# A change to a kernel

A Trainium2 kernel in Tile. Each change is traced through the code before it is run; then its result is given, and at the end why.

## The inputs

From the reference program:

~~~python
D_MODEL = 1024
BATCH = 1
SEQ = 1024
DEPTH = 2
N_MIXERS = 2
N_LRU_LAYERS = (DEPTH + N_MIXERS - 1) // N_MIXERS
N_RWKV_LAYERS = DEPTH // N_MIXERS
D_RNN = 1280
LRU_BLOCKS = 10
LRU_BLOCK = D_RNN // LRU_BLOCKS
CONV_WIDTH = 4
LRU_C = 8.0
LRU_MIN_RAD = 0.9
LRU_MAX_RAD = 0.999
RW_HEAD = 64
RW_HEADS = D_MODEL // RW_HEAD
LORA_DECAY = 64
LORA_AAA = 64
LORA_MV = 32
LORA_GATE = 160
N_SHIFT_MIX = 6
RW_GN_EPS = 64e-5
D_FF = ((8 * D_MODEL // 3 + 255) // 256) * 256
D_PLE = 256
RMS_EPS = 1e-6
kernel_name = "hawk_rwkv7_interleaved_trunk"
_first_inputs = setup_inputs
_narrow_inputs = setup_inputs
~~~

The reference program's inputs, by name, type and shape:

~~~text
x: float32 [1, 1024, 1024]
p: float32 [2, 1, 1024, 256]
norm_mix: float32 [2, 1024]
norm_ffn: float32 [2, 1024]
norm_ple: float32 [2, 1024]
norm_final: float32 [1024]
lru_w_in: float32 [1, 1024, 2560]
lru_b_in: float32 [1, 2560]
lru_conv_w: float32 [1, 4, 1280]
lru_conv_b: float32 [1, 1280]
lru_w_gate_a: float32 [1, 10, 128, 128]
lru_b_gate_a: float32 [1, 1280]
lru_w_gate_x: float32 [1, 10, 128, 128]
lru_b_gate_x: float32 [1, 1280]
lru_lambda: float32 [1, 1280]
lru_w_out: float32 [1, 1280, 1024]
lru_b_out: float32 [1, 1024]
rw_mu: float32 [1, 6, 1024]
rw_w_rkv: float32 [1, 3, 1024, 1024]
rw_w_o: float32 [1, 1024, 1024]
rw_w0: float32 [1, 1024]
rw_w1: float32 [1, 1024, 64]
rw_w2: float32 [1, 64, 1024]
rw_a0: float32 [1, 1024]
rw_a1: float32 [1, 1024, 64]
rw_a2: float32 [1, 64, 1024]
rw_v0: float32 [0, 1024]
rw_v1: float32 [0, 1024, 32]
rw_v2: float32 [0, 32, 1024]
rw_g1: float32 [1, 1024, 160]
rw_g2: float32 [1, 160, 1024]
rw_k_k: float32 [1, 1024]
rw_k_a: float32 [1, 1024]
rw_r_k: float32 [1, 16, 64]
rw_ln_w: float32 [1, 1024]
rw_ln_b: float32 [1, 1024]
ffn_w_in: float32 [2, 1024, 5632]
ffn_w_out: float32 [2, 2816, 1024]
ple_w_proj: float32 [2, 256, 1024]
ple_w_gate: float32 [2, 1024, 1024]
~~~

## The kernel

This version passes the check below. Parts that the changes do not touch are left out, as marked.

~~~python
import math
from contextlib import ExitStack, nullcontext
import concourse.bass as bass
import concourse.tile as tile
from concourse import mybir
from concourse._compat import with_exitstack
F32 = mybir.dt.float32
F32R = mybir.dt.float32r
AF = mybir.ActivationFunctionType
ALU = mybir.AluOpType
PSUM = bass.MemoryType.PSUM
T = 1024
TH = 512
D = 1024
KD = 8
NR = 10
NF = 22
EPS = 1e-6
GN_EPS = 64e-5
NC = TH // 64
# ... lines 21 to 47 left out
class Kern:
    def __init__(self, ctx, tc, A):
        self.tc, self.nc, self.A = tc, tc.nc, A
        nc = self.nc
        def pool(name, **kw):
            return ctx.enter_context(tc.tile_pool(name=name, bufs=1, **kw))
# ... lines 54 to 56 left out
        self.rp = pool("rp")
        self.xp = pool("xp")
        self.tp = pool("tp")
        self.hp = pool("hp")
        self.pp = pool("pp", space=PSUM)
        self.ep = self.pe = None
# ... lines 63 to 68 left out
        self.items = []
        self.rn = [None, None]
# ... lines 71 to 82 left out
        self.xn = [None, None]
# ... lines 84 to 93 left out
    def mm(self, out, lhsT, rhs, start=True, stop=True):
# ... lines 95 to 99 left out
    def ready(self, st):
        lat, bank, cond = st.need
        return (cond is None or cond()) and max(lat, self.bank_free[self.bank_n % BANKS] if bank else 0.0)
    def tick(self, wait=False):
        while self.streams and (wait or self.clock >= self.hold):
            ran = False
            for st in [*self.streams]:
                t = self.ready(st)
                if t is not False and t <= self.clock:
                    self.step(st)
# ... lines 110 to 112 left out
    def step(self, st):
        try:
            lat, bank, cond = next(st.gen)
            st.need = (self.clock + lat * self.slack, bank, cond)
            self.hold = self.clock + self.gap
        except StopIteration:
            self.streams.remove(st)
# ... lines 120 to 122 left out
    def until(self, cond):
        self.tick(True)
        while not cond():
            ts = [t for t in map(self.ready, self.streams) if t is not False]
            self.clock = max(self.clock, min(ts))
            self.tick(True)
    def pause(self, lat):
        if self.streams:
            end = self.clock + lat
            while self.clock < end and self.streams:
                self.tick(True)
                ts = [t for t in map(self.ready, self.streams) if t is not False]
                self.clock = min([end] + [t for t in ts if t > self.clock])
# ... lines 136 to 141 left out
    def sigmoid(self, out, x, bias=None, nbias=None):
        nc = self.nc
        if not self.region:
            nc.scalar.activation(out, x, AF.Sigmoid, **({} if bias is None else {"bias": bias}))
        else:
            nc.scalar.activation(out, x, AF.Exp, scale=-1.0, **({} if nbias is None else {"bias": nbias}))
            nc.scalar.activation(out, out, AF.Ln, bias=self.ones[: out.shape[0], 0:1])
            nc.scalar.activation(out, out, AF.Exp, scale=-1.0)
    def t2(self, nm, dt=F32):
        if nm in XN and self.region:
            return self.sp.tile([128, TH], dt, tag="x", name=nm, bufs=BX)
        return self.tp.tile([128, TH], dt, tag="t", name=nm, bufs=BT)
    def te(self, nm):
        return self.ep.tile([128, TH], F32, tag="t", name=nm, bufs=6)
    def ps(self, nm):
        if self.pe is not None:
            self.npe += 1
            if self.npe % 8 % 3:
                return self.pe.tile([128, TH], F32, tag="mm", name=nm, bufs=5)
        return self.pp.tile([128, TH], F32, tag="mm", name=nm, bufs=3)
    def xq(self, nm, ext=None):
        if ext is None:
            return self.xp.tile([128, 2, 2, TH], F32R, tag="xq", name=nm, bufs=6)
        return self.ep.tile([128, 2, 2, TH], F32R, tag=ext, name=nm, bufs={"xb": 4, "hid": 2}[ext])
    def ring(self, tag, shape, dt, bufs, more):
        if self.ep is not None:
            self.nring[tag] = n = (self.nring.get(tag, 0) + 1) % (bufs + more)
            if n >= bufs:
                return self.ep.tile(shape, dt, tag=tag, name=tag, bufs=more)
        return self.rp.tile(shape, dt, tag=tag, name=tag, bufs=bufs)
    def load_w(self, src, n, scale=None):
        nc = self.nc
        rows = src.shape[0]
# ... lines 175 to 181 stand in the diff
                    f, s = scale
                    i = f.shape[2]
                    rv = raw.rearrange("p (k i c) -> p k i c", i=i, c=s)
# ... lines 185 to 191 stand in the diff
                    nc.gpsimd.tensor_sub(hl[:rows, 1, :w], raw[:rows, :w], hl[:rows, 0, :w].bitcast(F32))
                else:
                    nc.gpsimd.tensor_scalar(hl[:rows, 0, :w], raw[:rows, :w], 1.0, 0.0, ALU.mult, ALU.add)
                    nc.vector.tensor_sub(hl[:rows, 1, :w], raw[:rows, :w], hl[:rows, 0, :w].bitcast(F32))
            hls.append(hl)
        return lambda i, a, b: hls[a // 512][:, i, a % 512 : a % 512 + b - a]
    def mm3(self, *products):
        n = max(len(p) for _, p in products)
        cut = (0, n) if len(products) == 1 else (0, 4, n) if n > 4 else (0, n - 1, n)
        for a, b in zip(cut, cut[1:]):
            for ps, pairs in products:
                for i in range(a, min(b, len(pairs))):
                    wh, wl, xh, xl = pairs[i] if not callable(pairs[i]) else pairs[i]()
                    self.mm(ps, wh, xh, i == 0, False)
                    self.tick()
                    self.mm(ps, wh, xl, False, False)
                    self.tick()
                    self.mm(ps, wl, xh, False, i == len(pairs) - 1)
                    self.tick()
                    if i % 4 == 3 and self.items:
                        self.items.pop(0)()
# ... lines 213 to 215 left out
    def halves(self, src, scale, xs, t, rows=128):
        w, m = {}, 512 // rows
        def pair(k):
            def f():
                c, a = k // m, k % m * rows
                if a == 0:
                    s = scale and (scale[0][:, c * m : c * m + m], scale[1])
                    w[c] = self.load_w(src[:, c * 512 : c * 512 + 512], 512, s)
                return (w[c](0, a, a + rows), w[c](1, a, a + rows), *xs(k, t))
            return f
        return [pair(k) for k in range(KD)]
    def wx(self, w, nk, xs, t):
        return [(w(0, k * 128, k * 128 + 128), w(1, k * 128, k * 128 + 128), *xs(k, t)) for k in range(nk)]
    def split(self, hi, lo, src, pool=False):
        nc = self.nc
        with self.aux():
            nc.scalar.copy(hi, src)
            (nc.gpsimd if pool else nc.vector).tensor_sub(lo, src, hi.bitcast(F32))
    def sq_add(self, k, t, first, pool=False):
        nc = self.nc
        if first:
            self.acc[t] = (self.ep if t and self.ep is not None else self.np).tile([128, TH], F32, tag="acc", name="acc", bufs=1)
            nc.scalar.activation(self.acc[t], self.h(k, t), AF.Square)
        else:
            sq = self.te("sq") if pool else self.t2("sq")
            nc.scalar.activation(sq, self.h(k, t), AF.Square)
            (nc.gpsimd if pool else nc.vector).tensor_add(self.acc[t], self.acc[t], sq)
    def rstd(self, t, r=None):
        nc = self.nc
        if not self.region:
            self.ln_exp()
        ps = self.ps("nps")
        if r is None:
            self.pause(PN)
        self.mm(ps, self.ones, self.acc[t])
        r = self.t2("rstd") if r is None else r
        nc.scalar.activation(r, ps, AF.Ln, bias=self.eps[:, 0:1], scale=1.0 / D)
        nc.scalar.activation(r, r, AF.Exp, scale=-0.5)
        return r
    def scaled(self, dst, k, t, gname, gi, r):
        self.nc.vector.scalar_tensor_tensor(dst, self.h(k, t), self.v(gname, gi + k), r, ALU.mult, ALU.mult)
    def norm_xn(self, t, gname, gi, keep=False, pool=()):
        r = self.rstd(t)
        self.rn[t] = None
        ext = "xb" if self.ep is not None and t == 1 else None
        self.xn[t] = [self.xq("xn", ext) for _ in range(4)]
        for k in range(KD):
            x = self.t2("xn")
            self.scaled(x, k, t, gname, gi, r)
            if keep:
# ... lines 266 to 271 stand in the diff
            self.raw = []
        if k % 2 == 0:
            self.raw.append(self.xq("raw"))
        hi, lo = self.raw[k // 2][:, 0, k % 2, :], self.raw[k // 2][:, 1, k % 2, :]
        with self.aux():
            nc.scalar.activation(hi, self.h(k, t), AF.Copy, scale=self.v(gname, gi + k))
            nc.vector.scalar_tensor_tensor(lo, self.h(k, t), self.v(gname, gi + k), hi.bitcast(F32), ALU.mult, ALU.subtract)
        if k == KD - 1:
            self.xn[t] = self.raw
    def raw_norm(self, t, keep=True):
        def norm():
            self.rn[t] = self.rstd(t, self.acc[t] if keep else self.t2("rstd"))
        self.items = [lambda: None, norm]
    def settle(self):
        while self.items:
            self.items.pop(0)()
    def xs(self, k, t):
        q = self.xn[t][k // 2]
        return q[:, 0, k % 2, :], q[:, 1, k % 2, :]
    def order(self, n, tail, ts):
        if len(ts) == 1:
            return [(i, ts[0]) for i in range(n)]
# ... lines 294 to 299 left out
    def out_proj(self, wload, nk, hid, ts, bias=None, last=False, nxt=None, raw=None):
        nc = self.nc
        ws = {}
        for nts in self.lead(self.order(KD, 4 if last else 0, ts), LEAD_O):
            qs = []
            for n, t in nts:
                if n not in ws:
                    ws[n] = wload(n)
                qs.append((self.ps("ops"), self.wx(ws[n], nk, hid, t)))
            self.mm3(*qs)
            self.flush()
            for (n, t), (ps, _) in zip(nts, qs):
                hs = self.h(n, t)
                with self.aux():
                    if bias is not None:
                        nc.vector.scalar_tensor_tensor(hs, ps, bias(n), hs, ALU.add, ALU.add)
                    else:
                        nc.vector.tensor_add(hs, hs, ps)
                if last:
                    self.sq_add(n, t, n == 0)
                    if raw is not None:
                        self.raw_x(n, t, *raw)
                    if n == KD - 1:
                        nxt(t)
    def hawk_consts(self):
        nc, cp = self.nc, self.cp
        lam = self.vec[:, _OFF["lam"] : _OFF["lam"] + NR]
        w = self.t2("lam")[:, 0 : 5 * NR].rearrange("p (i n) -> p i n", n=NR)
        ab, e, s, s2, acc = (w[:, i, :] for i in range(5))
        nc.vector.scalar_tensor_tensor(ab, lam, -1.0, lam, ALU.mult, ALU.max)
        nc.scalar.activation(e, ab, AF.Exp, scale=-1.0)
# ... lines 331 to 333 left out
        nc.vector.tensor_mul(s2, s, s)
        nc.vector.tensor_scalar(acc, s2, 1.0 / 19, 1.0 / 17, ALU.mult, ALU.add)
        for m in (15, 13, 11, 9, 7, 5, 3, 1):
            nc.gpsimd.tensor_mul(acc, acc, s2)
# ... lines 338 to 350 left out
    def hawk_w(self, c):
        A = self.A
        return [self.load_w(A["w_in"][NR + c], 1024), self.load_w(A["w_in"][c], 1024), self.load_w(A["w_gate"][c], 256)]
    def hawk_tile(self, c, ts=(0, 1)):
# ... lines 355 to 359 left out
        for t in ts:
# ... lines 361 to 377 left out
            pa = self.ps("pa")
# ... lines 379 to 408 left out
    def hawk(self, nxt):
        A = self.A
        c0 = 0
        for g in (3, 3, 4):
            if c0 == 0:
                gens = {}
                for c, t in HORD:
                    if t is None:
                        self.norm_xn(1, "norm_mix", 0, pool=(1, 3, 5, 7))
                    elif (c, t) in gens:
                        for _ in gens[c, t]:
                            pass
                    else:
                        gens[c, t] = self.hawk_tile(c, t)
                        next(gens[c, t])
            else:
                for c in range(c0, c0 + g):
                    for _ in self.hawk_tile(c):
                        pass
            ms = [self.hk[c][0] for c in range(c0, c0 + g)]
            self.out_proj(
                lambda n: self.load_w(A["w_out"][n, :, c0 * 128 : (c0 + g) * 128], g * 128),
                g, lambda k, t: (ms[k][:, 0, t, :], ms[k][:, 1, t, :]), (0, 1),
                bias=(lambda n: self.v("b_out", n)) if c0 == 0 else None, last=c0 + g == NR, nxt=nxt)
            c0 += g
    def ffn(self, l, ts, nxt, groups=(2, 4, 4, 4, 4, 4), f0=0, raw=None):
        nc, A = self.nc, self.A
        two = len(ts) == 2
        for g in groups:
            hd = {}
            for f in range(g):
                if two:
                    q = self.hid_tile(f, "hid")
                    for t in ts:
                        hd[f, t] = (q[:, 0, t, :], q[:, 1, t, :])
                else:
                    if f % 2 == 0:
                        q = self.xq("hid", "hid" if self.ep is not None and ts[0] == 1 else None)
                    hd[f, ts[0]] = (q[:, 0, f % 2, :], q[:, 1, f % 2, :])
                for t in ts:
                    pg, pu = self.ps("pg"), self.ps("pu")
                    if self.region and LEAD_F > 1 and f0 + f == 0:
                        self.mm3((pg, self.halves(A["ffn_in"][l, 0], None, self.xs, t)), (pu, self.halves(A["ffn_in"][l, NF], None, self.xs, t)))
                    else:
                        wg = self.load_w(A["ffn_in"][l, f0 + f], 1024)
                        wu = self.load_w(A["ffn_in"][l, NF + f0 + f], 1024)
                        self.mm3((pg, self.wx(wg, KD, self.xs, t)))
                        self.mm3((pu, self.wx(wu, KD, self.xs, t)))
                    sg = self.t2("sg")
                    if f0 + f == 0:
                        self.settle()
                    with self.aux():
                        rn = self.rn[t]
                        if rn is not None:
                            x = self.t2("pgr")
                            nc.vector.tensor_mul(x, pg, rn)
                            pg = x
                        if not self.region:
                            nc.scalar.activation(sg, pg, AF.Silu)
                        else:
                            self.sigmoid(sg, pg)
                            nc.vector.tensor_mul(sg, sg, pg)
                        nc.vector.tensor_mul(sg, sg, pu)
                        if rn is not None:
                            nc.vector.tensor_mul(sg, sg, rn)
                    self.split(*hd[f, t], sg)
            self.out_proj(
# ... lines 476 to 481 stand in the diff
        for t in ts:
            s = slice(t * TH, (t + 1) * TH)
            q = self.xq("ph", "hid" if len(ts) == 2 and t == 1 else None)
            for k in range(2):
                raw = self.t2("praw")
                nc.sync.dma_start(raw, A["p"][l, :, k, s])
                ph[k, t] = (q[:, 0, k, :], q[:, 1, k, :])
                self.split(*ph[k, t], raw)
        return ph
    def ple(self, l, ts, nxt, ph, n0=0, n1=KD, raw=None):
        nc, A = self.nc, self.A
        wg, wp = {}, {}
        for nts in self.lead(self.order(KD, 2, ts)[n0:n1], LEAD_E if n0 == 0 else 1):
            qs, pq = [], {}
            for n, t in nts:
                if len(nts) > 1:
                    qs.append((self.ps("pg"), self.halves(A["ple_gate"][l, n], None, self.xs, t)))
                else:
                    wg[n] = self.load_w(A["ple_gate"][l, n], 1024)
                    qs.append((self.ps("pg"), self.wx(wg[n], KD, self.xs, t)))
                    wp[n] = self.load_w(A["ple_proj"][l, n], 256)
            if len(nts) > 1:
                pq[n] = self.ps("pq")
                wp[n] = self.load_w(A["ple_proj"][l, n], 256)
                self.mm3((pq[n], self.wx(wp[n], 2, lambda k, t: ph[k, t], t)))
            self.mm3(*qs)
            self.settle()
            for (n, t), (pg, _) in reversed([*zip(nts, qs)]):
                if n not in pq:
                    if n not in wp:
                        wp[n] = self.load_w(A["ple_proj"][l, n], 256)
                    pq[n] = self.ps("pq")
                    self.mm3((pq[n], self.wx(wp[n], 2, lambda k, t: ph[k, t], t)))
                sg = self.t2("sg")
                with self.aux():
                    if self.rn[t] is not None:
                        nc.vector.tensor_mul(sg, pg, self.rn[t])
                        pg = sg
                    self.sigmoid(sg, pg)
                    nc.vector.tensor_mul(sg, sg, pq[n])
                    nc.vector.tensor_add(self.h(n, t), self.h(n, t), sg)
                self.sq_add(n, t, n == nts[-1][0] and nts[0][0] == 0)
                if raw is not None:
                    self.raw_x(n, t, *raw)
                if n == KD - 1:
                    nxt(t)
    def ple_last(self, l, t, ph, n=KD - 1):
        nc, A = self.nc, self.A
        self.ln_exp()
        wg, wp = self.load_w(A["ple_gate"][l, n], 1024), self.load_w(A["ple_proj"][l, n], 256)
        for k in (1, 3, 5):
            nc.gpsimd.tensor_scalar(self.h(k, t), self.h(k, t), self.v("norm_final", k), None, ALU.mult)
        r = self.te("r")
        for s in (slice(0, TH // 2), slice(TH // 2, TH)):
            def part(pairs):
                return [(wh, wl, xh[:, s], xl[:, s]) for wh, wl, xh, xl in pairs]
            pg, pq = self.ps("pg")[:, s], self.ps("pq")[:, s]
# ... lines 539 to 545 stand in the diff
            nc.vector.tensor_add(h, h, sg)
            nc.scalar.activation(sq, h, AF.Square)
            ps = self.ps("nps")[:, s]
            self.mm(ps, self.ones, self.acc[t][:, s], True, False)
            self.mm(ps, self.ones, sq, False, True)
            nc.scalar.activation(r[:, s], ps, AF.Ln, bias=self.eps[:, 0:1], scale=1.0 / D)
            nc.scalar.activation(r[:, s], r[:, s], AF.Exp, scale=-0.5)
            for k in range(0, KD, 2):
                x = self.t2("fin").rearrange("p (k c) -> p k c", k=2)
                for i in range(2):
                    if k + i in (1, 3, 5):
                        nc.gpsimd.tensor_mul(x[:, i], self.h(k + i, t)[:, s], r[:, s])
# ... lines 558 to 560 left out
                nc.sync.dma_start(A["out"][:, k : k + 2, t * TH + s.start : t * TH + s.stop], x)
    def final(self, t):
        nc = self.nc
        r = self.rstd(t)
        for k in range(KD):
            x = self.t2("fin")
            self.scaled(x, k, t, "norm_final", 0, r)
            nc.sync.dma_start(self.A["out"][:, k, t * TH : (t + 1) * TH], x)
    def rwkv_consts(self):
# ... lines 570 to 577 left out
        for k, x in self.nb.items():
            nc.vector.tensor_scalar(x, self.vec[:, _OFF[k] : _OFF[k] + 8], -1.0, None, ALU.mult)
        self.xlast = cp.tile([128, KD], F32, name="xlast")
        self.last = cp.tile([128, 4], F32, name="last")
        self.m12 = cp.tile([128, 3, KD, 2], F32, name="m12")
        for i, j in enumerate((1, 4, 5)):
# ... lines 584 to 590 left out
        self.h_d = {(k, t): self.dr.tile([128, TH], F32, name=f"h{k}{t}") for k in range(KD) for t in range(2)}
        self.hb_d = [self.dr.tile([128, TH], F32, name=f"hb{k}") for k in range(KD)]
        self.xn_d = [self.dr.tile([128, TH], F32, name=f"xn{k}") for k in range(KD)]
        self.vt_d = [[self.dr.tile([64, 2, NC, 64], F32, name=f"vt{j}{t}") for t in range(2)] for j in range(KD)]
        self.act_d = {(nm, j, t): self.dr.tile([128, TH], F32, name=f"{nm}{j}{t}")
                      for nm in "rkvwagobq" for j in range(KD) for t in range(2)}
    def pre_rwkv(self, t):
        nc = self.nc
        def norm():
            self.rn[t] = r = self.rstd(t, self.acc[t])
            for k in range(KD):
                nc.sync.dma_start(self.h_d[k, t], self.h(k, t))
                (nc.gpsimd if k % 2 and self.region else nc.vector).tensor_mul(self.h(k, t), self.h(k, t), r)
                if t == 0:
                    nc.vector.tensor_copy(self.xlast[:, k : k + 1], self.H[0][:, k, TH : TH + 1])
        if self.region:
            self.items = [lambda: None] * IN + [norm]
        else:
            norm()
    def xn_b(self, k0, k1):
        if k0 == 0:
            self.xn[1] = [self.xq("xn") for _ in range(4)]
# ... lines 613 to 621 left out
    def rwkv_mix(self, xn, j, ext=None):
        nc = self.nc
        m = [self.xq("mix", ext) for _ in range(4)]
        def xs(k, t):
            return m[k // 2][:, 0, k % 2, :], m[k // 2][:, 1, k % 2, :]
# ... lines 627 to 634 left out
    def rwkv_proj(self, t):
        nc, A = self.nc, self.A
        xn = self.H[0]
# ... lines 638 to 641 left out
        def first(ws, rows=128):
            xs = self.xs
# ... lines 644 to 646 left out
        def shifted(cur, prev, p0, n, i):
            z, y = self.t2("z"), self.t2("y")
            last = self.last[0:n, i : i + 1]
# ... lines 650 to 735 left out
        def proj(i, j, nm, ext=None, xs=None, mid=None, n0=4):
            if xs is None:
                xs = self.rwkv_mix(xn, j, ext)
# ... lines 739 to 777 left out
        def loras():
            q = self.xq("lora")
            ws = [(A["lora_" + nm], (self.m12[:, i], 64)) for i, nm in enumerate("wa")]
            pw, pa = first(ws) if self.region else (*first(ws[:1]), *first(ws[1:]))
# ... lines 782 to 794 left out
        nc, A = self.nc, self.A
# ... lines 796 to 804 left out
    def scan(self):
        nc, sp, pp = self.nc, self.sp, self.spp
# ... lines 807 to 809 left out
        q0, q1, q2, q3, ev, od, lo, hi = (cst[:, i : i + 1] for i in range(448, 456))
        NG = 8
        S = [[None, None] for _ in range(NG)]
        V_ = [None] * NG
        ys_ = [None] * NG
        s1 = [0] * NG
        inv = [0] * NG
        s2 = [0] * NG
# ... lines 818 to 825 left out
        def ld(nm, j, t, tt=tt):
# ... lines 827 to 834 left out
        held = []
# ... lines 836 to 845 left out
        def stage1():
# ... lines 847 to 858 left out
            nxt = None
            for P, (t, g, jj) in enumerate(order):
                G, j = 4 * t + g, 2 * g + jj
                if nxt is None:
                    yield 0, False, have("awkr", j, t)
                    nxt = prep(t, j)
# ... lines 865 to 876 left out
                PC = sp.tile([128, NC], F32, tag="PC", name="PC", bufs=4)
# ... lines 878 to 882 left out
                for c4 in range(0, NC, 4):
# ... lines 884 to 893 left out
                    if c4 + 4 == NC:
                        nc.vector.scalar_tensor_tensor(rt, rt, self.v("r_k", j), kt, ALU.mult, ALU.mult)
                        nc.sync.dma_start(self.act_d["b", j, t], rt)
                        nxt = None
                        if P + 1 < len(order):
                            t_, g_, jj_ = order[P + 1]
                            if have("awkr", 2 * g_ + jj_, t_)():
                                nxt = prep(t_, 2 * g_ + jj_)
# ... lines 902 to 926 left out
                SV = sp.tile([128, NC, 2, 64], F32, tag="SV", name="SV", bufs=3)
# ... lines 928 to 949 left out
        def inverse():
# ... lines 951 to 962 left out
            for G in range(NG):
                yield 0, False, (lambda: s1[G] % 10 == 2)
                with ahead():
                    X = sp.tile([128, 16, 2, 16], F32, tag="inv", name="X", bufs=3)
# ... lines 967 to 1022 left out
        def stage2():
            ahead = lambda: self.ahead(AHEAD_S2)
            for G in range(NG):
# ... lines 1026 to 1029 left out
                for c in range(NC):
# ... lines 1031 to 1035 left out
                    for jj in range(2):
                        PC, ZLs, BKt, _, RBs, SV = S[G][jj]
# ... lines 1038 to 1059 left out
                    if upd:
                        for ps, ZL, RB, z, ss, PC, BKt, SV, V, yp in T:
                            for hh, me, ot in HV:
                                self.mm(ps[me, 2, :], BKt[:, c, hh, :], SV[:, c, hh, :])
                            with ahead():
                                for hh, me, ot in HV:
                                    dst = SV[me, c + 1, hh, :] if c < NC - 1 else ss[me]
                                    nc.vector.scalar_tensor_tensor(
                                        dst, ps[me, 2, :], PC[me, c : c + 1], ss[me], ALU.mult, ALU.add)
# ... lines 1069 to 1071 left out
                    if upd and c == NC - 1:
                        for j, x in zip(pairs, T):
                            nc.sync.dma_start(self.st_d[j], x[4])
                    if cc == 3:
                        with ahead():
                            for jj in range(2):
                                y = ys[jj][:, (c - 3) * 64 : (c + 1) * 64].rearrange("p (c s) -> p c s", s=64)
                                nc.scalar.copy(y, yps[:, jj])
                                nc.vector.tensor_add(y, y, self.zu[jj][:, 3:7])
                    s2[G] = c + 1
# ... lines 1082 to 1084 left out
        def norm2():
            for G in range(NG):
                t, g = G // 4, G % 4
                for jj, j in enumerate((2 * g, 2 * g + 1)):
                    yield 0, False, (lambda: s2[G] == NC and have("g", j, t)())
# ... lines 1090 to 1104 left out
                    nc.scalar.activation(sq, sq, AF.Exp, scale=-0.5)
# ... lines 1106 to 1115 left out
        self.clock = self.hold = 0.0
# ... lines 1117 to 1122 left out
    def rwkv_o(self, t, k0, k1):
        if k0 == 0:
            ext = "xb" if self.ep is not None and t == 1 else None
            self.xn[t] = [self.xq("on", ext) for _ in range(4)]
        for k in range(k0, k1):
            o = self.t2("on")
            self.nc.sync.dma_start(o, self.act_d["o", k, t])
            self.split(*self.xs(k, t), o)
    def rwkv_out(self, t, k0, k1, last=False, nxt=None, raw=None):
        self.out_proj(lambda n: self.load_w(self.A["w_o"][n, :, k0 * 128 : k1 * 128], (k1 - k0) * 128),
                      k1 - k0, lambda k, t: self.xs(k0 + k, t), (t,), last=last, nxt=nxt, raw=raw)
@with_exitstack
def tile_trunk(ctx, tc, A, stop=None):
    K = Kern(ctx, tc, A)
    nc = tc.nc
    def extra(c):
        K.ep = c.enter_context(tc.tile_pool(name="ep", bufs=1))
        K.pe = c.enter_context(tc.tile_pool(name="pe", bufs=1, space=PSUM))
        K.H[1] = K.ep.tile([128, KD, TH + 1], F32, name="h1")
    with ExitStack() as c:
        extra(c)
        K.hawk_consts()
        for t in range(2):
            for k in range(KD):
                nc.sync.dma_start(K.h(k, t), A["x"][:, k, t * TH : (t + 1) * TH])
                K.sq_add(k, t, k == 0, t == 1)
            if t == 0:
# ... lines 1150 to 1162 stand in the diff
        for k in range(KD):
            nc.sync.dma_start(K.hb_d[k], K.h(k, 1))
        loras, proj = K.rwkv_proj(0)
        loras()
        K.ln_exp()
        proj(1, 2, "k", "xb")
        proj(0, 0, "r")
    K.ep = K.pe = None
    c = ExitStack()
    K.scan_begin(c.enter_context(tc.tile_pool(name="sp", bufs=1)),
                 c.enter_context(tc.tile_pool(name="spp", bufs=1, space=PSUM)))
    K.scan()
    proj(2, 3, "v", mid=lambda: K.xn_b(0, 4), n0=N0)
# ... lines 1176 to 1178 left out
    def raw_ple(t):
        K.raw_norm(t, False)
        ph.update(K.ple_in(0, (t,)))
    K.ffn(0, (1,), raw_ple, (2, 4, 4, 4, 4), 4, ("norm_ple", 0))
    K.ple(0, (1,), K.pre_rwkv, ph, raw=("norm_mix", 8))
# ... lines 1184 to 1188 left out
    proj(2, 3, "v", mid=lambda: K.rwkv_o(0, 0, 4), n0=NV)
    assert not K.items
    K.flush()
    K.until(lambda: K.n2[2])
    K.rwkv_o(0, 4, 6)
    K.rwkv_in(0)
    K.rwkv_out(0, 0, 6)
    K.until(lambda: K.n2[3])
    K.slack, K.gap = PACE[1]
    K.rwkv_o(0, 6, KD)
    K.rwkv_out(0, 6, KD, True, K.raw_norm, ("norm_ffn", 8))
    ph = {}
    K.ffn(1, (0,), None, FA)
    K.until(lambda: not K.streams)
    c.close()
# ... lines 1204 to 1213 stand in the diff
    k, n = w.shape
    return w.reshape(k // 128, 128, n // 128, 128).transpose(2, 1, 0, 3).reshape(n // 128, 128, k)
def _cols(a):
    return a.reshape(-1, 128).T
def layout(i):
    import numpy as np
    f = np.ascontiguousarray
    vec = {
        "norm_mix": i["norm_mix"], "norm_ffn": i["norm_ffn"], "norm_ple": i["norm_ple"], "norm_final": i["norm_final"],
        "b_in": i["lru_b_in"], "conv_w": i["lru_conv_w"], "conv_b": i["lru_conv_b"], "b_a": i["lru_b_gate_a"],
        "b_x": i["lru_b_gate_x"], "lam": i["lru_lambda"], "b_out": i["lru_b_out"], "mu": i["rw_mu"], "w0": i["rw_w0"],
        "a0": i["rw_a0"], "k_k": i["rw_k_k"], "k_a": i["rw_k_a"], "r_k": i["rw_r_k"], "ln_w": i["rw_ln_w"],
        "ln_b": i["rw_ln_b"],
    }
    w1, w2, a1, a2, g1, g2 = (i["rw_" + k][0] for k in ("w1", "w2", "a1", "a2", "g1", "g2"))
# ... lines 1229 to 1237 left out
    return {
        "x": f(i["x"][0].T.reshape(8, 128, 1024).transpose(1, 0, 2)),
        "p": f(i["p"][:, 0].transpose(0, 2, 1).reshape(2, 2, 128, 1024).transpose(0, 2, 1, 3)),
        "vec": f(np.concatenate([_cols(vec[k]) for k, _ in _VECS], axis=1)),
# ... lines 1242 to 1244 left out
        "ffn_in": f(np.stack([_tiles(w) for w in i["ffn_w_in"]])),
        "ffn_out": f(np.stack([_tiles(w) for w in i["ffn_w_out"]])),
# ... lines 1247 to 1250 left out
        "lora_g": f(_tiles(g1[:, :128])[0]),
        "lora_gb": f(np.concatenate([g1[:, 128:]] * 2, axis=1).reshape(8, 128, 64).transpose(1, 0, 2).reshape(128, 512)),
        "lora2_w": f(np.concatenate([w2, w2])),
        "lora2_a": f(np.concatenate([a2, a2])),
        "lora2_g": f(g2[:128]),
        "lora2_gb": f(np.concatenate([g2[128:]] * 3)),
        "cst": cst,
        "ple_proj": f(np.stack([_tiles(w) for w in i["ple_w_proj"]])),
        "ple_gate": f(np.stack([_tiles(w) for w in i["ple_w_gate"]])),
    }
def kernel(**inputs):
    import numpy as np
# ... lines 1263 to 1269 stand in the diff
    with tile.TileContext(nc) as tc:
        tile_trunk(tc, A)
    r = run_bass_kernel_spmd(nc, [{"in_" + n: a for n, a in arrays.items()}], core_ids=[0])
    out = r.results[0]["out"]
    return np.ascontiguousarray(out.transpose(1, 0, 2).reshape(1024, 1024).T).reshape(1, 1024, 1024)
~~~

## The check

Each version is built for the chip and then run in the instruction-level simulator with its race detector on. The run must end, and the outputs must be finite and agree with the reference within bounds. A version can fail by a data race, a semaphore race, a deadlock, NaN or inf, wrong values, a read of memory that it has not written, or a refusal by the build. The simulator fills memory that was never written with NaN and refuses most reads of bytes that still belong to an earlier tile. Tile gives a tile its slot at its first write; tiles of one tag take their slots in the order in which the code first writes them, while other ready work may be reordered; a deadlock over slots is found when the kernel is built.

## Change 1, to the kernel above

~~~diff
--- before.py
+++ after.py
@@ -175,7 +175,7 @@
         hls = []
         for c in range(0, n, 512):
             w = min(512, n - c)
-            raw = self.ring("raw", [128, 512], F32, 2, 2)
+            raw = self.ring("raw", [128, 512], F32, 2, 4)
             with self.aux():
                 nc.sync.dma_start(raw[:rows, :w], src[:, c : c + w])
                 if scale is not None:
@@ -185,7 +185,7 @@
                     q = 512 // (i * s)
                     f = f[:, c // (i * s) : c // (i * s) + q].unsqueeze(3)
                     nc.vector.tensor_mul(rv, rv, f.to_broadcast([128, q, i, s]))
-            hl = self.ring("whl", [128, 2, 512], F32R, 4, 4)
+            hl = self.ring("whl", [128, 2, 512], F32R, 4, 7)
             with self.aux():
                 if self.half:
                     nc.scalar.copy(hl[:rows, 0, :w], raw[:rows, :w])
@@ -266,6 +266,19 @@
                 self.nc.sync.dma_start(self.xn_d[k], x)
             self.split(*self.xs(k, t), x, k in pool)
         self.pause(4500)
+    def norm_later(self, t, gname, gi, keep=False):
+        r = self.rstd(t)
+        self.rn[t] = None
+        xn = [self.xq("xn", "xb") for _ in range(4)]
+        self.xn[t] = xn
+        def some(k0):
+            for k in (k0, k0 + 1):
+                x = self.t2("xn")
+                self.scaled(x, k, t, gname, gi, r)
+                if keep:
+                    self.nc.sync.dma_start(self.xn_d[k], x)
+                self.split(*self.xs(k, t), x)
+        self.items = [lambda k0=k0: some(k0) for k0 in range(0, KD, 2)]
     def raw_x(self, k, t, gname, gi):
         nc = self.nc
         if k == 0:
@@ -476,6 +489,126 @@
                 lambda n: self.load_w(A["ffn_out"][l, n, :, f0 * 128 : (f0 + g) * 128], g * 128),
                 g, lambda k, t: hd[k, t], ts, last=f0 + g == NF, nxt=nxt, raw=raw)
             f0 += g
+    def norm_s(self, t, gname, gi):
+        nc = self.nc
+        r = self.rstd(t)
+        self.rn[t] = None
+        b11 = self.xq("xs", "xb")
+        t12 = [self.xq("xs", "xb") for _ in range(2)]
+        b2 = [self.xq("xs", "xb"), self.xq("xs")]
+        t34 = [self.xq("xs") for _ in range(2)]
+        def two(x):
+            return x.rearrange("p (b s) -> p b s", s=TH // 2)
+        def put(dst, src, lo):
+            nc.scalar.copy(dst[0], src)
+            lo.tensor_sub(dst[1], src, dst[0].bitcast(F32))
+        a, b = slice(0, TH // 2), slice(TH // 2, TH)
+        for k in range(4):
+            x, y, u, v = (self.t2("xn") for _ in range(4))
+            self.scaled(x, k, t, gname, gi, r)
+            self.scaled(y, k + 4, t, gname, gi, r)
+            q = b11.rearrange("p i a (b s) -> p i (a b) s", s=TH // 2)
+            put([q[:, i, k, :] for i in range(2)], x[:, a], nc.vector)
+            nc.vector.tensor_sub(u[:, a], x[:, b], x[:, a])
+            nc.vector.tensor_sub(u[:, b], y[:, b], u[:, a])
+            nc.gpsimd.tensor_sub(v[:, a], y[:, b], x[:, b])
+            nc.vector.tensor_sub(v[:, b], y[:, a], u[:, b])
+            for q, src, lo in ((t12, u, nc.vector), (b2, y, nc.vector), (t34, v, nc.gpsimd)):
+                q = q[k // 2].rearrange("p i a (b s) -> p i a b s", s=TH // 2)
+                put([q[:, i, :, k % 2, :] for i in range(2)], two(src), lo)
+        def pair(q, j):
+            return lambda k, i: q[k // 2].rearrange("p i a (b s) -> p i a b s", s=TH // 2)[:, i, j, k % 2, :]
+        self.xsb = {
+            "B11": lambda k, i: b11.rearrange("p i a (b s) -> p i (a b) s", s=TH // 2)[:, i, k, :],
+            "T1": pair(t12, 0), "T2": pair(t12, 1), "B21": pair(b2, 0), "B22": pair(b2, 1),
+            "T3": pair(t34, 0), "T4": pair(t34, 1),
+        }
+    def strassen_w(self, g, u):
+        nc = self.nc
+        g0, u0, u1, g1 = raw = [self.ring("raw", [128, 512], F32, 2, 4) for _ in range(4)]
+        for x, src in zip(raw, (g[:, 0:512], u[:, 0:512], u[:, 512:1024], g[:, 512:1024])):
+            nc.sync.dma_start(x, src)
+        s1, s2, s3, s4 = (self.te("ws") for _ in range(4))
+        def split(x, lo):
+            hl = self.ring("whl", [128, 2, 512], F32R, 4, 7)
+            nc.scalar.copy(hl[:, 0, :], x)
+            lo.tensor_sub(hl[:, 1, :], x, hl[:, 0, :].bitcast(F32))
+            return lambda k, i: hl[:, i, k * 128 : k * 128 + 128]
+        w = {"A11": split(g0, nc.gpsimd)}
+        nc.vector.tensor_add(s1, u0, u1)
+        w["S1"] = split(s1, nc.gpsimd)
+        nc.vector.tensor_sub(s2, s1, g0)
+        w["S2"] = split(s2, nc.vector)
+        nc.vector.tensor_sub(s4, g1, s2)
+        w["A12"] = split(g1, nc.gpsimd)
+        w["S4"] = split(s4, nc.vector)
+        nc.vector.tensor_sub(s3, g0, u0)
+        w["S3"] = split(s3, nc.gpsimd)
+        w["A22"] = split(u1, nc.gpsimd)
+        return w
+    def ffn_s(self, l, t, nxt, groups, mid=None, raw=None):
+        nc, A = self.nc, self.A
+        a, b = slice(0, TH // 2), slice(TH // 2, TH)
+        def prod(ps, w, x, start, stop):
+            for k in range(4):
+                wh, wl, xh, xl = w(k, 0), w(k, 1), x(k, 0), x(k, 1)
+                for i, (p, q) in enumerate(((wh, xh), (wh, xl), (wl, xh))):
+                    nc.tensor.matmul(ps[:, a], lhsT=p, rhs=q, start=start and k + i == 0, stop=stop and k == 3 and i == 2,
+                                     skip_group_check=True)
+        X = self.xsb
+        f, hd, hold, todo = 0, {}, None, None
+        def finish(last):
+            w, pa, s4, sg, fq, fj = last
+            def seven():
+                prod(pa, w["S3"], X["T3"], False, False)
+                nc.vector.tensor_add(s4[:, a], pa[:, a], s4[:, a])
+            def four():
+                prod(pa, w["A22"], X["T4"], False, True)
+                nc.vector.tensor_mul(sg[:, b], sg[:, b], s4[:, a])
+                nc.vector.tensor_mul(sg[:, a], sg[:, a], pa[:, a])
+                self.split(fq[:, 0, fj, :], fq[:, 1, fj, :], sg)
+            return seven, four
+        def out(f0, g, last):
+            self.out_proj(
+                lambda n: self.load_w(A["ffn_out"][l, n, :, f0 * 128 : (f0 + g) * 128], g * 128),
+                g, lambda k, t: (hd[f0 + k][0][:, 0, hd[f0 + k][1], :], hd[f0 + k][0][:, 1, hd[f0 + k][1], :]),
+                (t,), last=last, nxt=nxt, raw=raw if last else None)
+        nq = 0
+        for g in groups:
+            for i in range(g):
+                if i % 2 == 0:
+                    q = self.xq("hid", "hid" if nq % 2 else None)
+                    nq += 1
+                hd[f + i] = q, i % 2
+                w = self.strassen_w(A["ffn_in"][l, f + i], A["ffn_in"][l, NF + f + i])
+                pa, pb, pc = self.ps("sA"), self.ps("sB"), self.ps("sC")
+                st, s4, sg = (self.t2(x) for x in ("st", "s4", "sg"))
+                seven, four = finish(hold) if hold else (lambda: None,) * 2
+                prod(pa, w["A11"], X["B11"], True, False)
+                nc.scalar.copy(st[:, a], pa[:, a])
+                seven()
+                prod(pb, w["S1"], X["T1"], True, False)
+                nc.scalar.copy(s4[:, a], pb[:, a])
+                prod(pa, w["S2"], X["T2"], False, False)
+                nc.scalar.copy(st[:, b], pa[:, a])
+                four()
+                prod(pc, w["A12"], X["B21"], True, True)
+                nc.vector.tensor_add(sg[:, a], pc[:, a], st[:, a])
+                prod(pb, w["S4"], X["B22"], False, True)
+                nc.vector.tensor_add(sg[:, b], pb[:, a], st[:, b])
+                nc.scalar.activation(sg, sg, AF.Silu)
+                hold = w, pa, s4, sg, q, i % 2
+                if todo is not None:
+                    out(*todo)
+                    todo = None
+            todo = f, g, f + g == NF
+            f += g
+        seven, four = finish(hold)
+        seven()
+        four()
+        if mid is not None:
+            mid()
+        out(*todo)
     def ple_in(self, l, ts):
         nc, A = self.nc, self.A
         ph = {}
@@ -539,7 +672,8 @@
             self.mm3((pg, part(self.wx(wg, KD, self.xs, t))))
             self.mm3((pq, part(self.wx(wp, 2, lambda k, t: ph[k, t], t))))
             sg, sq, h = self.te("sg")[:, s], self.te("sq")[:, s], self.h(n, t)[:, s]
-            nc.scalar.activation(sg, pg, AF.Exp, scale=-1.0)
+            nc.vector.tensor_mul(sg, pg, self.rn[t][:, s])
+            nc.scalar.activation(sg, sg, AF.Exp, scale=-1.0)
             nc.scalar.activation(sg, sg, AF.Ln, bias=self.ones[:, 0:1])
             nc.scalar.activation(sg, sg, AF.Exp, scale=-1.0)
             nc.vector.tensor_mul(sg, sg, pq)
@@ -1150,13 +1284,13 @@
                 K.w0 = K.hawk_w(0)
                 K.norm_xn(0, "norm_mix", 0)
                 K.rwkv_consts()
-        K.hawk(lambda t: K.norm_xn(t, "norm_ffn", 0, t == 1))
+        K.hawk(lambda t: K.norm_s(t, "norm_ffn", 0) if t == 0 else None)
         ph = {}
         def norm_ple(t):
             ph.update(K.ple_in(0, (t,)))
             K.norm_xn(t, "norm_ple", 0)
         K.half = True
-        K.ffn(0, (0,), norm_ple)
+        K.ffn_s(0, 0, norm_ple, (4, 4, 4, 4, 4, 2), lambda: K.norm_later(1, "norm_ffn", 0, True))
         K.ffn(0, (1,), None, (2,), 0)
         K.ple(0, (0,), K.pre_rwkv, ph, raw=("norm_mix", 8))
         K.ffn(0, (1,), None, (2,), 2)
@@ -1204,10 +1338,9 @@
     extra(ctx)
     K.items = [lambda: None] * 2 + [lambda: K.rwkv_o(1, 0, 4)] + [lambda: None] * 1 + [lambda: K.rwkv_o(1, 4, KD), lambda: (K.rwkv_in(1), [ph.update(K.ple_in(1, (t,))) for t in range(2)])]
     K.ffn(1, (0,), lambda t: K.norm_xn(0, "norm_ple", 8), FB, NF - sum(FB))
-    K.rwkv_out(1, 0, KD, True, lambda t: K.norm_xn(t, "norm_ffn", 8))
-    K.ple(1, (0,), K.final, ph, 0, 4)
-    K.ffn(1, (1,), lambda t: K.norm_xn(t, "norm_ple", 8))
-    K.ple(1, (0,), K.final, ph, 4, KD)
+    K.rwkv_out(1, 0, KD, True, lambda t: K.norm_s(t, "norm_ffn", 8))
+    K.ple(1, (0,), K.final, ph)
+    K.ffn_s(1, 1, K.raw_norm, (4, 4, 4, 4, 4, 2), raw=("norm_ple", 8))
     K.ple(1, (1,), None, ph, 0, KD - 1)
     K.ple_last(1, 1, ph)
 def _tiles(w):
@@ -1263,7 +1396,7 @@
     import concourse.bacc as bacc
     from concourse.bass_utils import run_bass_kernel_spmd
     arrays = layout({k: np.asarray(v) for k, v in inputs.items()})
-    nc = bacc.Bacc("TRN2", target_bir_lowering=False, num_devices=1)
+    nc = bacc.Bacc("TRN2", target_bir_lowering=False, num_devices=1, dynamic_dma_scratch_size=1024)
     A = {n: nc.dram_tensor("in_" + n, a.shape, mybir.dt.from_np(a.dtype), kind="ExternalInput").ap()
          for n, a in arrays.items()}
     A["out"] = nc.dram_tensor("out", (128, 8, 1024), F32, kind="ExternalOutput").ap()
~~~

### Trace

1. The hunks in order.
   - `load_w`: the `raw` ring goes from 2+2 to 2+4 tiles of 2 KiB, and `whl` from 4+4 to 4+7 tiles of 4 KiB. The growth is in pool `ep`.
   - `norm_later`: four `xb` tiles, one `t2` tile for `rstd`, and four deferred entries in `self.items`.
   - `norm_s`: four `xb` tiles, three `xq` tiles and four `t2` tiles per `k`, giving the operands in `self.xsb`.
   - `strassen_w`: four `raw`, four `te("ws")`, seven `whl`.
   - `ffn_s`: three PSUM tiles and three `t2` tiles per feature tile, and `hid` tiles alternating between `ep` and `xp`.
   - `ple_last`: one multiply by `self.rn[t]`.
   - `tile_trunk`: layer 0 with t=0 and layer 1 with t=1 use `norm_s`/`ffn_s`. The last one passes `K.raw_norm` as `nxt` and `raw=("norm_ple", 8)`.
   - `kernel`: `dynamic_dma_scratch_size=1024`.

2. Space. `ep` grows by 2·2048 + 3·4096 = 16384 bytes. The Trainium skill (SBUF) gives the descriptor scratch as 16 KiB per partition. If the argument is in bytes per partition, about 15 KiB comes back and the net growth is about 1 KiB. `BT`, `BX` and several pools are left out, so the total cannot be formed.

3. Is the algebra right? Take A11=g0, A12=g1, A21=u0, A22=u1, and B11=x[a], B12=x[b], B21=y[a], B22=y[b].
   - The code forms S1=A21+A22, S2=S1−A11, S3=A11−A21 and S4=A12−S2.
   - It forms T1=B12−B11, T2=B22−T1 and T3=B22−B12. `v[:, b]` = B21−T2 is the negative of the usual T4, so the last product is added.
   - `sg[:, a]` = P2+P1 = C11, and `sg[:, b]` = P5+P3+(P1+P6) = C12.
   - `s4` = (P1+P6+P7)+P5 = C22, and `pa` ends as P1+P6+P7+A22(B21−T2) = C21.
   
   The gate halves meet the up halves of the same columns, so the products are correct.

4. Do the layouts match? With `q` as `p i a b s`, `q[:, i, :, k % 2, :]` is [128,2,256], the shape of `two(u)`. `pair(t12, j)` reads index `j` of `a` and `k % 2` of `b`. For `b11`, `(a b)` is k=0..3. Each is written under the index by which it is read.

5. PSUM accumulation. `pa` starts with `start and k + i == 0`, and later products carry `start=False` on the same 256 columns. No other group opens in that bank while `pa` lives, since each tile owns one bank. The Trainium skill (PSUM) says a matmul without `first_mm` adds where the bit is set, and that a synchronised read in mid-group is allowed. The GpSimd operands are all SBUF, and each VectorE add or multiply has at most one PSUM input. This closes.

6. Slots in `ffn_s`. `pa` is held over one `out_proj`, and eight banks in two pools leave room for the others. The `whl` tiles S3 and A22 are also held over it. Can seven new tiles block them? `seven` and `four` need only the old weights, `X`, `pa`, `s4`, `sg` and a `hid` tile, none of them behind the new `whl` writes, so they can run and free the slots.

7. `norm_later`'s items. `mid()` sets four of them, then `out(*todo)` runs with g=2. In `mm3` the printed pop needs `i % 4 == 3`, and i stops at 1. `K.ffn(0, (1,), None, (2,), 0)` then reads `self.xs(0, 1)` at i=0, while its own `settle` stands after both products. Is the tile written by then? It would need a pop in `flush` or in the lines left out after the printed pop. Those lines are not shown, so this remains open.

8. Layer 1, `xq`. `norm_s(1)` needs three while `xn[0]` (4) and `ph` (1) still wait for `ple`. With six slots, `t34[0]` gets the free one, while `b2[1]` and `t34[1]` wait. Does `ple` need them? It does not; it needs `t2` slots behind the k=2,3 tiles, of which `y` and `v` (four) stay held. That passes if `BT` is not small, and `BT` is left out.

9. The end of layer 1. `nxt(t)` calls `raw_norm(1)` with `keep=True`, so `self.rn[t] = self.rstd(t, self.acc[t] if keep else ...)` puts the norm factor into the `acc` tile itself. For t=1 with `ep` open, that tile is `self.ep.tile(..., tag="acc", bufs=1)`. The layer 0 helper before a `ple` passes `False` and gets a `t2` tile.

10. Who needs a second `acc`? `K.ple(1, (1,), None, ph, 0, KD - 1)` calls `self.sq_add(n, t, n == nts[-1][0] and nts[0][0] == 0)`. On its first trip this is `first`, so a new `acc` tile is created, to be written by `AF.Square`. There is one slot, and the old tile still holds `rn[1]`. That is read for n=0..6 by `tensor_mul(sg, pg, self.rn[t])`, and now in both halves of `ple_last` by `nc.vector.tensor_mul(sg, pg, self.rn[t][:, s])`. The new `acc` can therefore be written only after the second-half read.

11. Can the second-half read run before the new `acc` exists? Its data (`pg` from raw `xn`, and `rn`) do not need `acc`. Its output is `sg = self.te("sg")`, and this multiply is that tile's first write.
    - Tag `t` of `ep` in `ple_last` is first written in the order sg (half 1), sq (half 1), r, sg (half 2).
    - `r = self.te("r")` is created early, but first written by `nc.scalar.activation(r[:, s], ps, AF.Ln, ...)` in half 1.
    - That reads `ps`, which comes from `self.mm(ps, self.ones, self.acc[t][:, s], True, False)`, a read of the new `acc`.
    
    The circle is: new `acc` waits for the half-2 multiply; the half-2 `sg` waits behind `r` in its tag; `r` waits for the `acc` matmul; the matmul waits for the new `acc`. Free `te` slots (six) do not help, because the order of first writes holds them.

12. Could the first `acc` be elsewhere? `(self.ep if t and self.ep is not None else self.np)` gives `ep` for both tiles, because `extra(ctx)` has reopened it. Each uses tag `acc`, so the slot is the same. A larger `BT` would let the `sq` tiles pile up, but does not open the circle.

13. Weighing. The algebra, layouts and accumulation hold. The `acc` circle rests on printed lines only and exists on every schedule; it is a cycle over slots, which the build finds. The deferred `norm_later` items are a second danger, but hang on unseen lines. The forecast is a deadlock at build.

Verdict before the run: it deadlocks (chance of passing: 8 in 100).

### Result

The version deadlocked.

~~~text
DeadlockException: Deadlock detected!
Tile xs_24286 (needed by I-24304, InstTensorCopy from kernel.py::503) is waiting for a slot of tag 'xq' of pool 'xp' (bufs=6); all of that tag's slots are held by ph_23745, ph_23754, xn_23928, xn_23929, xn_23930, xn_23931.
Tile xn_24309 (needed by I-24316, InstTensorTensor from kernel.py::514) is waiting for a slot of tag 't' of pool 'tp' (bufs=5); all of that tag's slots are held by rstd_24278, xn_24291, xn_24306, xn_24307, xn_24308.
Tile pg_24585 (needed by I-24591, InstMatmult from kernel.py::95) is waiting for a slot of tag 'mm' of pool 'pe' (bufs=5); all of that tag's slots are held by pg_24370, pg_24531, pq_24400, pq_24453, pq_24507.
Tile pg_24639 (needed by I-24645, InstMatmult from kernel.py::95) is waiting for a slot of tag 'mm' of pool 'pp' (bufs=3); all of that tag's slots are held by pg_24423, pg_24477, pq_24561.
Tile whl_24750 (needed by I-24751, InstTensorCopy from kernel.py::191) is waiting for a slot of tag 'whl' (without tag= or offset=, a tile's tag is its name) of pool 'ep' (bufs=7); all of that tag's slots are held by whl_24577, whl_24582, whl_24588, whl_24631, whl_24696, whl_24739, whl_24744.
Tile raw_25070 (needed by I-25074, InstDMACopy from kernel.py::530) is waiting for a slot of tag 'raw' (without tag= or offset=, a tile's tag is its name) of pool 'rp' (bufs=2); all of that tag's slots are held by raw_24824, raw_24825.
Tile whl_24846 (needed by I-24847, InstTensorCopy from kernel.py::534) is waiting for a slot of tag 'whl' (without tag= or offset=, a tile's tag is its name) of pool 'rp' (bufs=4); all of that tag's slots are held by whl_24636, whl_24642, whl_24685, whl_24690.
Tile raw_24933 (needed by I-24937, InstDMACopy from kernel.py::530) is waiting for a slot of tag 'raw' (without tag= or offset=, a tile's tag is its name) of pool 'ep' (bufs=4); all of that tag's slots are held by raw_24748, raw_24822, raw_24931, raw_24932.
[cut]
~~~

## Trying a fix

Step 8 saw the place but missed a tile: both `ph_23745` and `ph_23754` are in `xp`, because each `ple_in` call passes one `t`. With `xn_23928` to `xn_23931` they fill all six `xq` slots. `xs_24286` is `t34[0]`, first written at k=0. Without it `xn_24291` (v) stays; with `rstd_24278` and k=1's x, y, u it fills `t` (5), so v, `xn_24309`, waits. The `sg` of `ple`, whose work would free `xn[0]`, comes behind it. The change's `norm_s` in `rwkv_out` before `ple` set this off. `ple` of t=0 must come first; it needs nothing from t=1. The message is cut; the same slip, waiting on a later reader, is the `acc` circle of steps 9 to 11. Step 7's pending items likely need a `settle`.

~~~diff
--- before.py
+++ after.py
@@ -1292,4 +1292,5 @@
         K.half = True
         K.ffn_s(0, 0, norm_ple, (4, 4, 4, 4, 4, 2), lambda: K.norm_later(1, "norm_ffn", 0, True))
+        K.settle()
         K.ffn(0, (1,), None, (2,), 0)
         K.ple(0, (0,), K.pre_rwkv, ph, raw=("norm_mix", 8))
@@ -1339,7 +1340,7 @@
     K.items = [lambda: None] * 2 + [lambda: K.rwkv_o(1, 0, 4)] + [lambda: None] * 1 + [lambda: K.rwkv_o(1, 4, KD), lambda: (K.rwkv_in(1), [ph.update(K.ple_in(1, (t,))) for t in range(2)])]
     K.ffn(1, (0,), lambda t: K.norm_xn(0, "norm_ple", 8), FB, NF - sum(FB))
+    K.ple(1, (0,), K.final, ph)
     K.rwkv_out(1, 0, KD, True, lambda t: K.norm_s(t, "norm_ffn", 8))
-    K.ple(1, (0,), K.final, ph)
-    K.ffn_s(1, 1, K.raw_norm, (4, 4, 4, 4, 4, 2), raw=("norm_ple", 8))
+    K.ffn_s(1, 1, lambda t: K.raw_norm(t, False), (4, 4, 4, 4, 4, 2), raw=("norm_ple", 8))
     K.ple(1, (1,), None, ph, 0, KD - 1)
     K.ple_last(1, 1, ph)
~~~

After `ple` of t=0, `xp` keeps one `ph`, so three `xs` and two `hid` tiles fit. At the end one `ph`, one `hid` and four `raw` make exactly six. With `False` the factor takes one of five `t` slots and `acc` is free for its next tile. `settle` does nothing if no item is left. `ffn_s` needs four `t` tiles at once (the held `s4` and `sg`, the new `st` and `s4`), within the count of five. The remaining risk is a further slot wait in the left-out lines or a numerical bound. Chance of passing: 77 in 100.

The patched version passed the check.

The run confirms the three changes together, not on a chip. The patch cures the slot fault. "must come first" is too strong: another tag for `t34` or `ph` would also break this circle, if there is room for its slots. That `xs_24286` is `t34[0]` follows from the numbers: after `rstd_24278` and its two activations, the seven `xs` tiles are 24281 to 24287, and the sixth is `t34[0]`. `K.raw_norm(t, False)` and `K.settle()` were not run alone. `settle` rests on a guess at left-out lines; `ffn`'s own stands after its products.

## Why change 1 failed

The rule that decides the case is the check's: tiles of one tag get their slots in the code's order of first writes, so a consumer behind a blocked tile in one tag cannot free the slots that the tile waits for in another. Before the change `norm_xn` took all four tiles for t=1 from `xb` and asked `xp` for none.

The `acc` circle follows the same rule on the printed lines, though no run showed it alone. With one slot, a norm factor kept in the old `acc` tile holds it until its last read, while the next `acc` has its first write earlier in the code.

On a chip. The build stops while the instructions are being ordered, so no program exists and nothing reaches a chip.

The trace in hindsight. The outcome was forecast rightly but reached by another cause: step 13 rested on the `acc` circle, which the printed part of the message does not name.

Step 8 stood at the real place but is false in "`ph` (1)" and "`t34[0]` gets the free one": no slot is free. Its close leaned on the left-out `BT`, which is 5, too small for the wait it describes. With `t34[0]` blocked, the queue for tag `t` stops already at the `v` tile of k=1.

The `acc` circle of steps 9 to 12 was not run alone; the patched version lacks it, through `K.raw_norm(t, False)`. Step 7's doubt is not settled by either result: the patched version calls `K.settle()` before the layer 0 `ffn` of t=1, which writes any tiles still pending.

To carry over. When a new stage takes slots of a tag that earlier stages still hold, count each call that fills that tag, and check that the consumer which frees them does not queue, in another tag, behind the waiting stage.
